# A change to a kernel

A Trainium2 kernel in raw Bass. Each change is traced through the code before it is run; then its result is given, and at the end why.

## The inputs

From the reference program:

~~~python
D_MODEL = 1024
BATCH = 1
SEQ = 256
DEPTH = 2
MEM_LEN = 256
SB_HEADS = 8
SB_HEAD_DIM = 64
SB_WIDTH = SB_HEADS * SB_HEAD_DIM
SB_BLOCK = 128
GDN_HEADS = 4
GDN_HEAD_DIM = 128
GDN_WIDTH = GDN_HEADS * GDN_HEAD_DIM
GDN_CHUNK = 64
CONV_WIDTH = 4
MIX_WIDTH = SB_WIDTH + GDN_WIDTH
OFF_SB = 3 * SB_WIDTH
OFF_GQKV = OFF_SB + 3 * GDN_WIDTH
OFF_GZ = OFF_GQKV + GDN_WIDTH
OFF_GA = OFF_GZ + GDN_HEADS
N_IN = OFF_GA + GDN_HEADS
XATTN_HEADS = 4
XATTN_HEAD_DIM = D_MODEL // XATTN_HEADS
D_FF = 2816
RMS_EPS = 1e-6
L2_EPS = 1e-6
F32 = jnp.float32
HEAD_DIM = 64
ROPE_DIM = HEAD_DIM // 4
ROPE_THETA = 500000.0
Q_BLOCK = 128
NEG_INF = -1e30
POS_BIG = 1e30
MOBA_HEADS = 6
MOBA_BLOCK = 256
MOBA_TOPK = 3
NSA_HEADS = 4
NSA_CMP_LEN = 32
NSA_CMP_STRIDE = 16
NSA_CMP_HIDDEN = 4 * HEAD_DIM
NSA_SLC_BLOCK = 64
NSA_SLC_TOPN = 16
NSA_WINDOW = 512
FOX_HEADS = 6
N_BRANCH = 3
MOBA_W = MOBA_HEADS * HEAD_DIM
NSA_W = NSA_HEADS * HEAD_DIM
FOX_W = FOX_HEADS * HEAD_DIM
def setup_inputs(seed=0):
    out = dict(first_inputs(seed))
    for name, value in second_inputs(seed + 1).items():
        if name != "x":
            out[name + "_2"] = value
    return out
def setup_inputs(seed=0):
    import zlib
    import numpy as np
    out = dict(_drawn_inputs(seed))
    spreads = {}
    factors = {'ffn1_norm': 4.082,
     'sb_out_norm': 3.547,
     'gdn_out_norm': 5.709,
     'xattn_norm': 8.0,
     'mem_norm': 8.0,
     'ffn2_norm': 6.21,
     'norm_g_2': 6.303,
     'b_gate_2': 8.0,
     'moba_qk_g_2': 8.0,
     'nsa_q_g_2': 8.0,
     'nsa_k_g_2': 8.0,
     'fox_qk_g_2': 8.0,
     'cmp_pe_2': 4.578}
    for name, (base, spread) in spreads.items():
        noise = np.random.default_rng([zlib.crc32(name.encode()), seed]).standard_normal(out[name].shape)
        drawn = base * np.exp(spread * noise) if base else spread * noise
        out[name] = jnp.asarray(drawn.astype(out[name].dtype))
    for name, factor in factors.items():
        out[name] = (out[name] * factor).astype(out[name].dtype)
    return out
~~~

## The kernel

This version passes the check below. Parts that the changes do not touch are left out, as marked.

~~~python
from contextlib import ExitStack, contextmanager
import numpy as np
import concourse.bass as bass
from concourse import mybir
F32 = mybir.dt.float32
F32R = mybir.dt.float32r
ALU = mybir.AluOpType
AF = mybir.ActivationFunctionType
AX = mybir.AxisListType.X
P = 128
T = 256
D = 1024
KD = D // P
LAYERS = 2
FF = 2816
KF = FF // P
EPS = 1e-6
UB = 8
UNIT = UB * P
RU, HU = 10, 6
OPEN = 4
ENC_UNITS, DEC_UNITS = 200, 79
UNITS_ALL = LAYERS * (ENC_UNITS + DEC_UNITS)
DEC0 = LAYERS * ENC_UNITS
U_DOWN, U_MIX, U_G, U_K, U_WOUT, U_CROSS, U_XO, U_FFN2 = 44, 66, 78, 94, 110, 118, 126, 134
U_VH, U_FV, U_Z, U_CMP, U_GL, U_UP, U_OUT = 16, 20, 23, 31, 39, 63, 71
SB_HEADS, GH = 8, 4
XH = 4
LEVELS = 7
NH = 4
NCMP = (T - 32) // 16 + 1
TRI = 3 * P
BIG = 1e30
GROUPS = 4
ROPED = (8, 8, 4, 0)
ROPE_GAINS = (((0, 6), (1, 2)), ((1, 4), (2, 4)), ((3, 2), (4, 2)))
# ... lines 37 to 43 stand in the diff
    def __init__(self, **widths):
        self.at, n = {}, 0
        for name, w in widths.items():
            self.at[name] = (n, n + w)
            n += w
        self.n = n
    def __call__(self, table, name):
        a, b = self.at[name]
        return table[:, a:b]
CONST = Columns(ones=P, eps=1, pad=7, ident=P, bones=P, le=P, ge=P, level=LEVELS * P, rot=P, sbn=P, nge=P, nones=P, causal=T,
                cmpn=2 * NCMP, cmpm=2 * NCMP, two8=8, two18=18, two32=32, cos_t=32, sin_t=32, cos_end=NCMP, sin_end=NCMP, pad2=2, final=KD)
FIRST = P + 8
ENC = Columns(g_ffn1=KD, g_mix=KD, g_x=KD, g_mem=KD, g_ffn2=KD, conv=48, g_sb=4, g_gdn=1, alog=GH, dt=GH, wab=KD * 8)
DEC = Columns(g_n=KD, wgf=KD * 18, bgate=24, qkg=16, qkr=80, pe=32, w2k=256, w2v=128, kcg=1, bf=6)
SHARED = dict(qk_full="gu_full", q_full="gu_full", m_sum="down_full", t_full="down_full", f_sum="ab_full",
              qt_full="g_full", fv_part="row_full", fv_full="gcol_full",
              gf_full="os_full", hid_full="f_full", hid_turned="l_full", gl_full="vt_full",
              kc_full="brow_full", vc_full="kt_full", fcol_full="gram_full", kcs_full="kq_full",
              krot_full="xy_full", cs_full="y_full", ct_full="xyt_full", o_part="vn_full", up_full="ks_full",
              m_rstd="ff_e", q="ff_e", f_rstd="ff_e", few="m_sq", xo_hi="m_sq", behind="m_hi", p="m_hi",
              pt="v_sb", f_sq="v_sb", qk_sq="ab", qn="zl", qk_rstd="b_e", masks="l_sb", v="y0", fv="a_sb",
              gf="o_out", gate_e="o_sq", ft="os_out", z_out="ys", hid_s="l_sq",
              hid_e="gz_e", kc_sq="l_ln", vc="l_rstd", forget_hi="dte", kcs_ln="eg", kcs_rstd="yy",
              pc_e="f_out", gl_s="vn", ptc="ss", mg_hi="go_sq", fgain="y", wab="g_r", mx="g_r",
              half_bg="g_r", qk="ff", pn="ff", zs_in="m_ss", xo_lo="m_ss", wgf="m_ss", gg="m_lo", f_var="m_lo",
              f_ss="sp_sb", qk_ss="sp_sb", tok="g_out", rst="gcol", flat="dt", xf="mixed", lf="k_out",
              z_r="rr", gl_e="kb", fcol="kq", kcn="kend", kc="lt", pc_d="qkd", pcn="xt_up",
              nm="x_up", ob="r1", up_out="mix_lo")
FFN_UNITS = 3 * KF
WHOLE = frozenset(DEC0 + l * DEC_UNITS + U_CMP + n for l in range(LAYERS) for n in range(8))
SPLIT = [u for u in range(UNITS_ALL) if u not in WHOLE]
NTH = {u: n for n, u in enumerate(SPLIT)}
class Counts:
    def __init__(self, old=None):
        self.old, self.now = old, {}
    def before(self, path, sig):
        return self.old.now.get((path, sig, "before"), 0)
class Worker:
    def __init__(self, eng, name, sems, counts):
        self.e, self.name, self.sems, self.c = eng, name, sems, counts
        self.stack = [(("all",), None)]
        self.done, self.waited, self.names = [{}], [{}], [{}]
        self.last = None
    @contextmanager
# ... lines 88 to 123 left out
def build_program(nc, counts, arrays, out):
    with ExitStack() as ctx:
# ... lines 126 to 132 left out
        def sems(name):
            if name not in made:
                made[name] = ctx.enter_context(nc.semaphore(name))
            return made[name]
        banks = ctx.enter_context(nc.psum_tensor("bank", [P, 8, 512], F32))
        bank = [banks[:, i, :] for i in range(8)]
# ... lines 139 to 152 left out
        xs = rounded("xs", KD * 2 * T, xs_at)
# ... lines 154 to 194 left out
        af, a_ = parts("a", KF)
# ... lines 196 to 230 left out
        mixf, mix = xf, xs
# ... lines 232 to 293 left out
        def project(pe, w, x, nk, b, tell, each=None, half=2, part=None, ks=None, k0=0, cols=T):
            for j in range(half) if part is None else (part,):
                o = bank[b][:, j * T:(j + 1) * T]
                for k in ks or range(nk):
# ... lines 298 to 304 left out
                    piece = cols if j == 0 and k == 0 else T
                    for c in range(0, T, piece):
                        nc.tensor.matmul(o[:, c:c + piece], wh, lo(x, k0 + k)[:, c:c + piece], start=False, stop=False,
# ... lines 308 to 348 left out
        def first_pair(pe, w, x, b, tell, each='x_lo', made=-KD):
            for ks in (range(6), range(6, KD)):
                for j in range(2):
                    o = bank[b][:, j * T:(j + 1) * T]
                    for k in ks:
                        if pe.new(each, k + 1 + made):
                            pe.e.wait_ge(*pe.need(each, k + 1 + made))
                        wh, wl, first = w.two()
                        last = nc.tensor.matmul(o, wh, hi(x, k), start=j == 0 and k == 0, stop=False,
                            skip_group_check=True)
                        if first:
                            last.then_inc(sems("unit_begun"), 1)
                        nc.tensor.matmul(o, wh, lo(x, k), start=False, stop=False, skip_group_check=True)
                        last = nc.tensor.matmul(o, wl, hi(x, k), start=False, stop=k == KD - 1, skip_group_check=True)
                        if j == 1 and k == KD - 1:
                            last.then_inc(*pe.tell(tell))
        def token_sums(pe, b, wide=True, tall=True, src=None):
            pe.e.wait_ge(*pe.need('x_ss', 0))
            if wide:
                last = nc.tensor.matmul(bank[b][:, 0:T], ones, ssum, start=True, stop=True, skip_group_check=True)
            if tall:
                for t in range(2):
                    last = nc.tensor.matmul(bank[b][:, T + 2 * t:T + 2 * t + 2], ssum[:, t * P:(t + 1) * P],
                        ones[:, 0:2], start=True, stop=True, skip_group_check=True)
            last.then_inc(*pe.tell('x_sum'))
        block = ctx.enter_context(nc.Block())
        @block.sync
        def _(e):
            sp = Worker(e, "sp", sems, counts)
            e.dma_start(hg[:, 0:KD + 2 * T], arrays["x"][:, 0:KD + 2 * T]).then_inc(sems("loaded"), 16)
            e.dma_start(ring[:, 0, UNIT // 2:UNIT], arrays["w"][0][:, UNIT // 2:UNIT]).then_inc(sems("landed0"), 16)
            e.dma_start(ring[:, 1, :], arrays["w"][1]).then_inc(sems("landed1"), 16)
            for k, n, us in ((2, 2, (2, 3)), (4, 4, (4, 5, 6, 7))):
                e.dma_start(h[:, k:k + n, :], arrays["x"][:, KD + k * T:KD + (k + n) * T]).then_inc(
                    sems(f"loaded_x{k}"), 16)
                for u in us:
                    e.dma_start(ring[:, u, :], arrays["w"][u]).then_inc(sems(f"landed{u}"), 16)
            e.dma_start(const[:, 0:FIRST], arrays["const"][:, 0:FIRST]).then_inc(sems("loaded_const"), 16)
            for u in range(OPEN * 2, RU):
                e.dma_start(ring[:, u, :], arrays["w"][u]).then_inc(sems(f"landed{u}"), 16)
            rest = ((enc_par[:, :, :], arrays["enc"]), (const[:, FIRST:], arrays["const"][:, FIRST:]), (mf[:, :, 1, :], arrays["mem"]),
                    (dec_par[:, :, :], arrays["dec"]))
            for u in range(RU, UNITS_ALL):
                if u == 2 * OPEN + 8:
                    for dst, src in rest:
                        e.dma_start(dst, src).then_inc(sems("loaded_rest"), 16)
                if u == ENC_UNITS:
                    e.dma_start(mf[:, :, 1, :], arrays["mem"]).then_inc(sems("mem_again"), 16)
                e.wait_ge(sems("unit_begun"), u - RU + 2)
                e.dma_start(ring[:, u % RU, :], arrays["w"][u]).then_inc(sems(f"landed{u % RU}"), 16)
            done = 5 * (5 * LAYERS - 1)
            for j, (k, n) in enumerate(((0, 2), (2, 2), (4, 2), (6, 1), (7, 1))):
# ... lines 401 to 410 stand in the diff
                    for j in range(2):
                        o = bank[f][:, j * T:(j + 1) * T]
                        wh, wl, first = w.two()
                        last = nc.tensor.matmul(o, wh, hi(xs, k), start=j == 0 and k == 0, stop=False,
# ... lines 415 to 421 stand in the diff
                        last = nc.tensor.matmul(o, wl, hi(xs, k), start=False, stop=k == KD - 1, skip_group_check=True)
                        if j == 1 and k == KD - 1:
# ... lines 424 to 436 stand in the diff
                for b in FFN_BANKS:
                    project(pe, w, a_, KF, b, "down_full", "ff" if b == 5 else None)
        def mixer_pe(pe, w, l):
            with pe.scope("mix"):
                pe.e.wait_ge(sems("loaded_rest"), 64)
                first_pair(pe, w, xs, 0, "qk_full")
                token_sums(pe, 7)
                pe.e.wait_ge(*pe.need('m_ss', 0))
                nc.tensor.matmul(bank[6][:, 0:T], ones, mrstd, start=True, stop=True, skip_group_check=True)
                for t in range(2):
                    last = nc.tensor.matmul(bank[6][:, T + 2 * t:T + 2 * t + 2], mrstd[:, t * P:(t + 1) * P], ones[:, 0:2],
                        start=True, stop=True, skip_group_check=True)
                last.then_inc(*pe.tell('m_sum'))
                project(pe, w, xs, KD, 1, "qk_full")
                pe.e.wait_ge(*pe.need('wab', 1))
                pe.e.wait_ge(*pe.need('m_rstd', 1))
                project_few(pe, xs, wab, 8, 6, "few_full")
                for j in range(2, 4):
                    project(pe, w, xs, KD, j, "qk_full")
                project_tokens(pe, w, xs, 4, 4, 0, "v_full")
                pe.e.wait_ge(*pe.need('x_rstd', 1))
                pe.e.wait_ge(*pe.need('few', 1))
                turn_few(pe, few_ab, C('two8'), 8, 7, "ab_full")
                def scores(p):
                    pe.e.wait_ge(*pe.need('qk', 4))
                    pe.e.wait_ge(*pe.need('behind', 4))
                    b = 2 + p % 2 * 2
                    if p >= 2:
                        pe.e.wait_ge(*pe.need('a_sb', 2 * p - 2))
                    q, k = qT[:, p, :], kT[:, p, :]
                    for c, n in ((0, T), (T, P)):
                        for u in range(2):
                            o = u * 64
                            nc.tensor.matmul(bank[b + u][:, c:c + n], k[o:o + 64, c // 2:c // 2 + P],
                                q[o:o + 64, c // 2:T], start=c == 0, stop=False, skip_group_check=True)
                    for u in range(2):
                        nc.tensor.matmul(bank[b + u][:, 0:TRI], ident_s[:, :], behind_r[:, :], start=False, stop=True,
                            skip_group_check=True).then_inc(*pe.tell('z_full'))
                def sums(i):
                    b, s = 2 + i % 4, spm[:, i % 2, :]
                    pe.e.wait_ge(*pe.need('v_sb', 2))
                    pe.e.wait_ge(*pe.need('sp_sb', i + 1))
                    nc.tensor.matmul(bank[b][:, 0:T], C('nge'), s[:, 0:T], start=False, stop=False,
                        skip_group_check=True)
# ... lines 481 to 497 left out
                for i in range(SB_HEADS + 2):
                    if i < SB_HEADS:
# ... lines 500 to 503 left out
                        project(pe, w, xs, KD, i % 2, "g_full")
# ... lines 505 to 703 left out
        def cross_pe(pe, w):
            with pe.scope("cross"):
                def early_output(j):
                    pe.e.wait_ge(*pe.need('xo_lo', j + 1))
                    for b in CROSS_BANKS[:2]:
# ... lines 709 to 744 left out
                first_pair(pe, w, yx, 0, "q_full")
                token_sums(pe, 6, wide=False)
# ... lines 747 to 770 left out
                for b in CROSS_BANKS[2:]:
                    project(pe, w, xo, KD, b, "w_full", cols=P if b == CROSS_BANKS[2] else T)
        def hybrid_pe(pe, w, l):
            par = dec_par[:, l, :]
            with pe.scope("hybrid"):
# ... lines 776 to 787 left out
                for g in range(GROUPS):
                    b = g % 2 * 2
                    if g == 0:
                        project_tokens(pe, w, xs, b, 4, 0, "qk_full", "x_lo", range(KD - 1), -KD)
                        token_sums(pe, 7)
# ... lines 793 to 799 left out
                        project_tokens(pe, w, xs, b, 4, 0, "qk_full", "x_lo", (KD - 1,), -KD)
                    else:
                        project_tokens(pe, w, xs, b, 4, 0, "qk_full")
                        if g == GROUPS - 1:
                            pe.e.wait_ge(*pe.need('wgf', 1))
                            pe.e.wait_ge(*pe.need('x_rstd', 1))
                            project_few(pe, xs, wgf, 18, 7, "few_full")
                        turn_tokens(g - 1)
                project_tokens(pe, w, xs, 0, 4, 0, "v_full")
                turn_tokens(GROUPS - 1)
                project_tokens(pe, w, xs, 2, 2, 0, "fv_part")
                project_tokens(pe, w, xs, 2, 1, 2 * P, "fv_full")
# ... lines 812 to 814 left out
                for j in range(4):
# ... lines 816 to 819 left out
                    project(pe, w, xs, KD, j % 2, "z_full", cols=T if j else P)
# ... lines 821 to 831 left out
                def filler(n=4):
                    for _ in range(n):
# ... lines 834 to 839 left out
                        project(pe, w, xs, KD, j % 2, "gl_full", part=s // 2, ks=range(s % 2 * 4, s % 2 * 4 + 4))
# ... lines 841 to 972 left out
                for j, b in enumerate(OUT_BANKS):
                    if j < 2:
                        pe.e.wait_ge(*pe.need('gl_e', 11 + j))
                    if j == 0:
                        first_pair(pe, w, mg, b, "w_full", "mg_lo", 0)
# ... lines 978 to 980 left out
        def _(e):
# ... lines 982 to 987 left out
            for l in range(LAYERS):
                with pe.scope("encoder"):
                    ffn_pe(pe, w, begins=l == 0)
# ... lines 991 to 998 left out
        class Ahead:
            def __init__(self, w):
                self.w, self.u = w, 0
            def highs(self, upto):
                for u in range(self.u, min(upto, UNITS_ALL)):
                    if u not in WHOLE:
                        n = NTH[u]
                        s = n % HU
                        self.w.e.wait_ge(sems(f"landed{u % RU}"), 16 * (u // RU + 1))
                        if n >= HU:
                            self.w.e.wait_ge(sems("unit_begun"), SPLIT[n - HU] + 2)
                        nc.scalar.activation(w_hi[:, s * UNIT:(s + 1) * UNIT], ring[:, u % RU, :],
                            AF.Copy).then_inc(sems("w_hi"), 1)
                self.u = max(self.u, upto)
            def ahead(self, u):
                self.highs(u + HU - 1)
        def rsqrt_sums(a, b, dst, dst_t):
            nc.scalar.preload_act_table_set("natural_log_exp_and_others")
            a.e.wait_ge(*a.need('x_sum', 1))
            for t, src in ((dst, bank[b][:, 0:T]), (dst_t, bank[b][:, T:T + 4])):
                if t is not None:
                    nc.scalar.activation(t, src, AF.Ln, bias=C('eps'), scale=1.0 / D).then_inc(*a.tell())
            a.e.wait_ge(*a.own())
            for t, last in ((dst, dst_t is None), (dst_t, True)):
                if t is not None:
                    nc.scalar.activation(t, t, AF.Exp, scale=-0.5).then_inc(*a.tell('x_rstd' if last else None))
        def next_act(a, s, x, gain, units, final=False):
            if final:
                a.e.wait_ge(*a.need('fgain', 0))
            for j in range(4):
                s.ahead(units[j])
                for k in (2 * j, 2 * j + 1):
                    if j == 3 or k % 2 == 0:
                        a.e.wait_ge(*a.need('h', j + 1 if j < 3 else k - 2))
                    nc.scalar.activation(hi(x, k), h[:, k, :], AF.Copy, scale=gain[:, k:k + 1]).then_inc(*a.tell('x_hi'))
                nc.scalar.activation(sq[:, 2 * j:2 * j + 2, :], h[:, 2 * j:2 * j + 2, :],
                    AF.Square).then_inc(*a.tell('x_sq'))
                if final:
                    for k in (2 * j, 2 * j + 1):
                        nc.scalar.activation(sqf[:, k, :], h[:, k, :], AF.Square,
                            scale=C("final")[:, k:k + 1]).then_inc(*a.tell('f_sq'))
        def memory_high(a, l, f):
            if f == 6:
                a.e.wait_ge(*((sems("mem_again"), 16) if l else (sems("loaded_rest"), 64)))
            if 6 <= f < 10:
                j = f - 6
                nc.scalar.activation(sq[:, 2 * j:2 * j + 2, :], mf[:, 2 * j:2 * j + 2, 1, :],
                    AF.Square).then_inc(*a.tell('m_sq'))
            if 10 <= f < 18:
                k = f - 10
                nc.scalar.activation(hi(ms, k), mf[:, k, 1, :], AF.Copy,
# ... lines 1050 to 1056 stand in the diff
                    s.ahead(u0 + 2 * f + 2)
                    a.e.wait_ge(*a.need('g_r', f + 1))
                    e = ebuf[:, f % 5, :]
                    nc.scalar.activation(e, e, AF.Silu).then_inc(*a.tell('ff_e'))
                    if mem is not None:
                        memory_high(a, mem, f)
                next_act(a, s, x, gain, [u0 + U_DOWN + 11 * (j + 1) // 2 for j in range(4)], final)
        def mixer_act(a, s, l):
            u0 = l * ENC_UNITS
            with a.scope("mix"):
                a.e.wait_ge(sems("loaded_rest"), 64)
                s.ahead(u0 + U_MIX + 2)
                rsqrt_sums(a, 7, rstd, rst[:, 0:4])
                a.e.wait_ge(*a.need('m_sum', 1))
                rsqrt(a, mrstd, bank[6][:, 0:T], 1.0 / D, None)
                rsqrt(a, rst[:, 4:8], bank[6][:, T:T + 4], 1.0 / D, "m_rstd")
                s.ahead(u0 + U_MIX + 4)
                a.e.wait_ge(*a.need('few_full', 1))
                nc.scalar.activation(few_ab[0:16, :], bank[6][0:16, :], AF.Copy).then_inc(*a.tell('few'))
                for r, c, scale in ((ident_s[:, :], ident, 1.0), (behind_r[:, 0:P], C('sbn'), 1.0),
                                    (behind_r[:, P:T], C('sbn'), 0.0), (behind_r[:, T:TRI], C('sbn'), 1.0)):
                    nc.scalar.activation(r, c, AF.Copy, scale=scale).then_inc(*a.tell('behind'))
                for j in (3, 4, 6):
                    s.ahead(u0 + U_MIX + 2 * j)
                for t in range(2):
                    a.e.wait_ge(*a.need('v_full', t + 1))
                    nc.scalar.activation(vS[:, t, :], bank[4 + t][:, :], AF.Copy,
                        scale=rst[:, 2 * t:2 * t + 1]).then_inc(*a.tell('v_sb'))
                a.e.wait_ge(*a.need('ab_full', 1))
                for t in range(2):
                    nc.scalar.activation(tiles(ab, 2)[:, t, :], bank[7][:, 8 * t:8 * t + 8], AF.Copy,
                        scale=rst[:, 2 * t:2 * t + 1]).then_inc(*a.tell('ab'))
                a.e.wait_ge(*a.need('zs_in', 2))
                nc.scalar.activation(zl, za, AF.Abs).then_inc(*a.tell())
                a.e.wait_ge(*a.own())
                nc.scalar.activation(zl, zl, AF.Exp, scale=-1.0).then_inc(*a.tell())
                a.e.wait_ge(*a.own())
                nc.scalar.activation(zl, zl, AF.Ln, bias=1.0).then_inc(*a.tell('zl'))
                nc.scalar.activation(ea, ENC(enc_par[:, l, :], 'alog'), AF.Exp).then_inc(*a.tell())
                nc.scalar.activation(tiles(bt, 2), tiles(ab, 2)[:, :, GH:2 * GH], AF.Exp,
                    scale=-1.0).then_inc(*a.tell('b_e'))
                def head(i):
                    u = i % 2
                    a.e.wait_ge(*a.need('z_full', i + 1))
# ... lines 1101 to 1204 left out
        def cross_act(a, s, l):
            u0 = l * ENC_UNITS
            with a.scope("cross"):
# ... lines 1208 to 1240 left out
                next_act(a, s, xs, ENC(enc_par[:, l, :], "g_ffn2"), [u0 + U_XO + n for n in (4, 4, 6, 8)])
        def hybrid_act(a, s, l):
            u0 = DEC0 + l * DEC_UNITS
            with a.scope("hybrid"):
# ... lines 1245 to 1314 left out
                s.highs(u0 + U_GL + 2)
                a.e.wait_ge(*a.need('hid_full', 1))
                nc.scalar.activation(hid_g, bank[5][:, 0:T], AF.Copy).then_inc(*a.tell('hid_s'))
                s.highs(u0 + U_GL + 3)
# ... lines 1319 to 1378 left out
                if l == LAYERS - 1:
                    s.highs(UNITS_ALL)
                else:
                    next_act(a, s, xs, DEC(dec_par[:, l + 1, :], "g_n"), units)
# ... lines 1383 to 1385 left out
        def _(e):
# ... lines 1387 to 1392 left out
            for k in range(KD):
                if k in (2, 4):
                    e.wait_ge(sems(f"loaded_x{k}"), 16)
                nc.scalar.activation(hi(xs, k), h[:, k, :], AF.Copy, scale=gain0[:, k:k + 1]).then_inc(*a.tell('x_hi'))
# ... lines 1397 to 1405 left out
                if k:
                    s.highs(k + 1)
# ... lines 1408 to 1410 left out
            s.highs(2 * OPEN + 4)
            e.wait_ge(sems("loaded_const"), 16)
            for l in range(LAYERS):
                with a.scope("encoder"):
                    u0 = l * ENC_UNITS
                    ffn_act(a, s, u0, xs, ENC(par[l], "g_mix"), mem=l)
                    mixer_act(a, s, l)
                    cross_act(a, s, l)
                    ffn_act(a, s, u0 + U_FFN2, xs, ENC(par[l + 1], "g_ffn1") if l + 1 < LAYERS else fgain,
# ... lines 1420 to 1423 left out
        class Lows:
            def __init__(self, w):
                self.w, self.u = w, 0
            def lows(self, upto):
                for u in range(self.u, min(upto, UNITS_ALL)):
                    if u not in WHOLE:
                        s, r = NTH[u] % HU, u % RU
                        self.w.e.wait_ge(sems("w_hi"), NTH[u] + 1)
                        nc.vector.tensor_tensor(w_lo[:, r * UNIT:(r + 1) * UNIT], ring[:, r, :],
                            w_hi[:, s * UNIT:(s + 1) * UNIT].bitcast(F32), ALU.subtract).then_inc(sems("w_lo"), 1)
                self.u = max(self.u, upto)
            def ahead(self, u):
                self.lows(u + HU - 2)
# ... lines 1437 to 1460 left out
                    y, hk = tiles(bank[b][:, :], 2)[:, k % 2:k % 2 + n, :], h[:, k:k + n, :]
                    if r is not None:
                        t = tmp[:, k % 2:k % 2 + n, :]
                        nc.vector.scalar_tensor_tensor(out=t, in0=y, scalar=scale, in1=repeat(r, n), op0=ALU.mult,
                            op1=ALU.mult).then_inc(*d.tell())
                        d.e.wait_ge(*d.own())
                        nc.vector.tensor_tensor(hk, t, hk, ALU.add).then_inc(*d.tell('h'))
                    else:
                        nc.vector.scalar_tensor_tensor(out=hk, in0=y, scalar=scale, in1=hk, op0=ALU.mult,
                            op1=ALU.add).then_inc(*d.tell('h'))
                if x is not None:
                    for k in (2 * j, 2 * j + 1):
                        low_part(d, x, gain, k)
                    sum_squares(d, j)
            if final:
                d.e.wait_ge(*d.need('f_sq', KD))
                for n in (4, 2):
                    nc.vector.tensor_tensor(sqf[:, 0:n, :], sqf[:, 0:n, :], sqf[:, n:2 * n, :],
                        ALU.add).then_inc(*d.tell())
                    d.e.wait_ge(*d.own())
                nc.vector.tensor_tensor(ssumf, sqf[:, 0, :], sqf[:, 1, :], ALU.add).then_inc(*d.tell('f_ss'))
        def memory_low(d, l, f):
            if f == 11:
                d.e.wait_ge(*d.need('m_sq', 4))
                for n in (4, 2):
                    nc.vector.tensor_tensor(sq[:, 0:n, :], sq[:, 0:n, :], sq[:, n:2 * n, :], ALU.add).then_inc(*d.tell())
                    d.e.wait_ge(*d.own())
                nc.vector.tensor_tensor(mrstd, sq[:, 0, :], sq[:, 1, :], ALU.add).then_inc(*d.tell('m_ss'))
            if 11 <= f < 19:
                k = f - 11
                d.e.wait_ge(*d.need('m_hi', k + 1))
                nc.vector.scalar_tensor_tensor(out=lo(ms, k), in0=mf[:, k, 1, :],
                    scalar=ENC(enc_par[:, l, :], "g_mem")[:, k:k + 1], in1=hi(ms, k).bitcast(F32), op0=ALU.mult,
                    op1=ALU.subtract).then_inc(*d.tell('m_lo'))
        def ffn_dve(d, s, u0, x, gain, final=False, mem=None):
            def scaled(f):
                d.e.wait_ge(*d.need('gu_full', f + 1))
                nc.vector.tensor_tensor(ebuf[:, f % 5, :], bank[f % 5][:, 0:T], rstd, ALU.mult).then_inc(*d.tell('g_r'))
            def silu_mul(f):
                d.e.wait_ge(*d.need('ff_e', f + 1))
                e = ebuf[:, f % 5, :]
                nc.vector.tensor_tensor(e, e, bank[f % 5][:, T:2 * T], ALU.mult).then_inc(*d.tell())
                d.e.wait_ge(*d.own())
                nc.vector.tensor_copy(hi(a_, f), e).then_inc(*d.tell())
# ... lines 1505 to 1511 stand in the diff
                    scaled(f)
                    if f:
                        silu_mul(f - 1)
                    if mem is not None:
                        memory_low(d, mem, f)
                silu_mul(KF - 1)
                next_dve(d, s, FFN_BANKS, "down_full", 0.5, rstd, x, gain,
                    [u0 + U_DOWN + 11 * (j + 1) // 2 for j in range(4)], final)
        def mixer_dve(d, s, l):
            par, u0 = enc_par[:, l, :], l * ENC_UNITS
            with d.scope("mix"):
                d.e.wait_ge(sems("loaded_rest"), 64)
                wf = tiles(ENC(par, 'wab'), KD)
                nc.vector.tensor_copy(tiles(wab[:, :], KD)[:, :, 0:8], wf).then_inc(*d.tell())
                d.e.wait_ge(*d.own())
                nc.vector.tensor_tensor(tiles(wab[:, :], KD)[:, :, 8:16], wf,
                    tiles(wab[:, :], KD)[:, :, 0:8].bitcast(F32), ALU.subtract).then_inc(*d.tell('wab'))
                s.ahead(u0 + U_MIX + 2)
                d.e.wait_ge(*d.need('x_rstd', 1))
                for j in range(4):
                    s.ahead(u0 + U_MIX + 2 * j + 2)
                    d.e.wait_ge(*d.need('qk_full', j + 1))
                    nc.vector.scalar_tensor_tensor(out=(qT if j < 2 else kT)[:, 2 * (j % 2):2 * (j % 2) + 2, :],
                        in0=tiles(bank[j][:, :], 2), scalar=0.125 if j < 2 else 1.0, in1=repeat(rstd, 2), op0=ALU.mult,
                        op1=ALU.mult).then_inc(*d.tell('qk'))
                s.ahead(u0 + U_G)
                d.e.wait_ge(*d.need('ab', 2))
                for t in range(2):
                    nc.vector.tensor_tensor(tiles(za, 2)[:, t, :], tiles(ab, 2)[:, t, 0:GH], ENC(par, 'dt'),
                        ALU.add).then_inc(*d.tell('zs_in'))
                d.e.wait_ge(*d.need('zl', 1))
                nc.vector.scalar_tensor_tensor(out=zl, in0=za, scalar=0.0, in1=zl, op0=ALU.max,
                    op1=ALU.add).then_inc(*d.tell())
                d.e.wait_ge(*d.own())
                d.e.wait_ge(*d.need('b_e', 1))
                for t in range(2):
                    nc.vector.scalar_tensor_tensor(out=tiles(gg, 2)[:, t, :], in0=tiles(zl, 2)[:, t, :], scalar=-1.0,
                        in1=ea, op0=ALU.mult, op1=ALU.mult).then_inc(*d.tell())
                nc.vector.tensor_scalar(bt, bt, 1.0, None, ALU.add).then_inc(*d.tell())
                d.e.wait_ge(*d.own())
                nc.vector.reciprocal(bt, bt).then_inc(*d.tell('gg'))
                def softplus(i):
                    u = i % 2
# ... lines 1555 to 1610 left out
                s.lows(u0 + U_K + 6)
                memory_keys(1)
                s.lows(u0 + U_K + 7)
# ... lines 1614 to 1634 left out
                s.lows(u0 + U_K + 8)
# ... lines 1636 to 1640 left out
                s.lows(u0 + U_K + 9)
                memory_keys(3)
                d.e.wait_ge(*d.need('start', 2))
                for lv in range(LEVELS):
# ... lines 1645 to 1656 left out
                    s.lows(u0 + U_K + 11 + 5 * lv // 4)
                d.e.wait_ge(*d.need('ks_full', 1))
                nc.vector.tensor_tensor(rr[:, 1, :], rr[:, 1, :], bank[4][:, :], ALU.subtract).then_inc(*d.tell('r1'))
                s.lows(u0 + U_WOUT + 6)
# ... lines 1661 to 1673 left out
                s.lows(u0 + U_WOUT + 9)
                next_dve(d, s, MIX_BANKS, "w_full", 1.0, None, yx, ENC(par, "g_x"),
                    [u0 + U_WOUT + n for n in (4, 6, 6, 6)])
        def cross_dve(d, s, l):
            u0 = l * ENC_UNITS
            with d.scope("cross"):
# ... lines 1680 to 1705 left out
                next_dve(d, s, CROSS_BANKS, "w_full", 1.0, None, xs, ENC(enc_par[:, l, :], "g_ffn2"),
                    [u0 + U_XO + n for n in (4, 4, 6, 8)])
        def hybrid_dve(d, w, l):
            par, u0 = dec_par[:, l, :], LAYERS * ENC_UNITS + l * DEC_UNITS
            with d.scope("hybrid"):
# ... lines 1711 to 1730 left out
                for g in range(GROUPS):
# ... lines 1732 to 1737 left out
                    w.lows(u0 + 4 * g + 9)
# ... lines 1739 to 1776 left out
                w.lows(u0 + U_Z)
# ... lines 1778 to 1812 left out
                w.lows(u0 + U_GL + 3)
# ... lines 1814 to 1901 left out
                for m, (j, br, used) in enumerate(UPS):
                    w.lows(u0 + U_UP + used // UB + (HU - 2 if m < 6 else 2))
# ... lines 1904 to 1915 left out
                next_dve(d, w, OUT_BANKS, "w_full", 1.0, None, xs if more else None,
                    DEC(dec_par[:, l + 1, :], "g_n") if more else None, [u0 + U_OUT + 2 * j + 2 for j in range(4)])
        @block.vector
        def _(e):
# ... lines 1920 to 1923 left out
            for k in range(KD):
                low_part(d, xs, gain0, k)
# ... lines 1926 to 1934 left out
                if k:
                    s.lows(k + 1)
            for j in range(4):
                sum_squares(d, j)
            s.lows(2 * OPEN + 4)
            for l in range(LAYERS):
                with d.scope("encoder"):
                    u0 = l * ENC_UNITS
                    ffn_dve(d, s, u0, xs, ENC(par[l], "g_mix"), mem=l)
# ... lines 1944 to 1949 left out
                    ffn_dve(d, s, u0 + U_FFN2, xs, ENC(par[l + 1], "g_ffn1") if l + 1 < LAYERS else fgain,
# ... lines 1951 to 1955 left out
        def _(e):
            g = Worker(e, "pool", sems, counts)
            e.wait_ge(sems("loaded_const"), 16)
# ... lines 1959 to 2038 left out
            rot[p + 8, p] = -1.0
        elif d[p] < 16:
            rot[p - 8, p] = 1.0
    put("rot", rot)
    inv = (f(500000.0) ** (-np.arange(0, 16, 2, dtype=f) / f(16))).astype(f)
    ang = np.arange(T, dtype=f)[None, :] * inv[:, None]
    cos, sin = np.ones((P, T), f), np.zeros((P, T), f)
    for p in range(P):
        if d[p] < 16:
            cos[p], sin[p] = np.cos(ang[d[p] % 8]), np.sin(ang[d[p] % 8])
    for name, v in (("cos_end", cos), ("sin_end", sin)):
        put(name, v.reshape(P, T // 16, 16)[:, 1:, 15])
    by_token = lambda v: v.T.reshape(2, P, 16).transpose(1, 0, 2)
    put("cos_t", by_token(cos[:16]))
    put("sin_t", by_token(np.concatenate([-sin[:8], sin[8:16]], 0)))
    put("final", np.asarray(final_norm).reshape(KD, P).T)
    put("eps", np.full((P, 1), EPS))
    put("pad", np.zeros((P, 7)))
    return c
def per_feature(v):
    return np.asarray(v).reshape(-1, P).T
def pack(cols, **parts):
    return np.concatenate([np.asarray(parts[n]).reshape(P, b - a) for n, (a, b) in cols.at.items()], 1)
def by_tile(w):
    k, n = w.shape
    return w.reshape(k // P, P, n // P, P).transpose(2, 0, 1, 3).reshape(-1, P, P)
def by_row(w):
    k, n = w.shape
    return w.reshape(k // P, P, n // P, P).transpose(0, 2, 1, 3).reshape(-1, P, P)
def pair_first(blocks):
    first = blocks[:2 * KD].reshape(2, KD, P, P)
    return np.concatenate([first[0, :6], first[1, :6], first[0, 6:], first[1, 6:], blocks[2 * KD:]], 0)
def by_feature(blocks):
    first = blocks[:2 * OPEN * KD].reshape(2 * OPEN, KD, P, P).transpose(1, 0, 2, 3).reshape(-1, P, P)
    return np.concatenate([first, blocks[2 * OPEN * KD:]], 0)
def by_head(blocks):
    first = blocks[:4 * KD].reshape(4, KD // 2, 2, P, P).transpose(1, 0, 2, 3, 4).reshape(-1, P, P)
    return np.concatenate([first, blocks[4 * KD:]], 0)
def by_parts(blocks):
    return blocks[[(2 * MIX_BANKS.index(b) + half) * KD + k for banks, ks in MIX_PARTS for k in ks for b in banks
                   for half in range(2)]]
def gate_up(w):
    return np.concatenate([by_tile(w[:, :FF]).reshape(KF, KD, P, P), by_tile(w[:, FF:]).reshape(KF, KD, P, P)],
# ... lines 2082 to 2092 stand in the diff
    out, n = {}, 0
    for name, width in SPLITS.items():
        out[name] = w[:, n:n + width]
        n += width
    return out
def hybrid_blocks(i, l):
    c = columns(i["w_in_2"][l])
    cat = lambda *names: np.concatenate([c[n] for n in names], 1)
    w1 = i["cmp_w1_2"][l].reshape(2, 32, 64, 2, P).transpose(1, 3, 0, 2, 4).reshape(64, P, P)
    up = [by_tile(i[n][l]) for n in ("w_up_moba_2", "w_up_nsa_2", "w_up_fox_2")]
    ups = np.concatenate([up[br][2 * UP_TILES[br][1] * j:2 * UP_TILES[br][1] * (j + 1)] for j, br, _ in UPS], 0)
    qk = cat("mq", "mk", "nq", "ksl", "kw", "fq", "fk", "kc", "vc")
    return [by_row(qk[:, 512 * g:512 * (g + 1)]) for g in range(GROUPS)] + [
            by_row(cat("mv", "vsl", "vw")), by_row(c["fv"][:, 0:256]), by_row(c["fv"][:, 256:384]),
            by_tile(cat("mz", "nz", "fz")), w1, by_tile(c["gl"]), ups, pair_first(by_tile(i["w_out_2"][l]))]
def lay_out(i):
    blocks = [b for l in range(LAYERS) for b in encoder_blocks(i, l)] + [b for l in range(LAYERS) for b in hybrid_blocks(i, l)]
    w = np.concatenate(blocks, 0)
    w = np.ascontiguousarray(w.reshape(UNITS_ALL, UB, P, P).transpose(0, 2, 1, 3).reshape(UNITS_ALL, P, UNIT))
    on_all = lambda v: np.broadcast_to(np.asarray(v), (P, len(v)))
    twice = lambda v: np.concatenate([v, v])[:, None]
    enc, dec = [], []
    for l in range(LAYERS):
        conv = i["conv_w"][l].reshape(4, 12, P).transpose(2, 1, 0)
        wab = i["w_in"][l][:, 3584:3592].reshape(KD, P, 8).transpose(1, 0, 2)
        enc.append(pack(ENC, g_ffn1=per_feature(i["ffn1_norm"][l]), g_mix=per_feature(i["mix_norm"][l]),
                        g_x=per_feature(i["xattn_norm"][l]), g_mem=per_feature(i["mem_norm"][l]),
                        g_ffn2=per_feature(i["ffn2_norm"][l]), conv=conv, g_sb=per_feature(i["sb_out_norm"][l]),
                        g_gdn=per_feature(i["gdn_out_norm"][l]), alog=on_all(i["a_log"][l]), dt=on_all(i["dt_bias"][l]),
                        wab=wab))
        c = columns(i["w_in_2"][l])
        wgf = np.concatenate([c["ng"], c["ff"]], 1).reshape(KD, P, 18).transpose(1, 0, 2)
        m, q, k, x = i["moba_qk_g_2"][l], i["nsa_q_g_2"][l], i["nsa_k_g_2"][l], i["fox_qk_g_2"][l]
        gains = [m[0]] * 3 + [m[1]] * 3 + [q] * 2 + [k[1], k[2]] + [x[0]] * 3 + [x[1]] * 3
        turned = [m[0], m[1], q, k[1], k[2]]
        behind = lambda v: np.concatenate([np.ones_like(v[:16]), v[16:]])
        w2 = i["cmp_w2_2"][l].reshape(2, 2, P, 64)
        dec.append(pack(DEC, g_n=per_feature(i["norm_g_2"][l]), wgf=wgf, bgate=per_feature(i["b_gate_2"][l]),
                        qkg=np.concatenate([twice(behind(v) if n < 10 else v) for n, v in enumerate(gains)], 1),
                        qkr=on_all(np.concatenate([v[:16] for v in turned])),
                        pe=i["cmp_pe_2"][l].transpose(0, 2, 1).reshape(P, 32),
                        w2k=np.concatenate([w2[0], w2[0]], 2).transpose(1, 0, 2), w2v=w2[1].transpose(1, 0, 2),
                        kcg=twice(k[0]), bf=on_all(i["b_f_2"][l])))
    feat = lambda x: x[0].T.reshape(KD, P, T).transpose(1, 0, 2)
# ... lines 2137 to 2152 left out
~~~

## The check

Each version is built for the chip and then run in the instruction-level simulator with its race detector on. The run must end, and the outputs must be finite and agree with the reference within bounds. A version can fail by a data race, a semaphore race, a deadlock, NaN or inf, wrong values, a read of memory that it has not written, or a refusal by the build. The simulator fills memory that was never written with NaN and refuses most reads of bytes that still belong to an earlier tile.

## Change 1, to the kernel above

~~~diff
--- before.py
+++ after.py
@@ -37,7 +37,7 @@
 TURNED = ((0, 1, 2, 3), (4, 5, 6, 7), (8, 9, 10, 11, 12), (13, 14, 15, 16))
 TURNS = [(g, part[i:i + 2]) for g, part in enumerate(TURNED) for i in range(0, len(part), 2)]
 NORM_BANKS = (6, 7, 4, 5)
-FFN_BANKS, MIX_BANKS, CROSS_BANKS, OUT_BANKS = (5, 6, 7, 2), (0, 1, 4, 5), (0, 1, 2, 7), (0, 1, 6, 7)
+FFN_BANKS, MIX_BANKS, CROSS_BANKS, OUT_BANKS = (5, 6, 7, 4), (0, 1, 4, 5), (0, 1, 4, 7), (0, 1, 6, 7)
 MIX_PARTS = ([((0, 1), (k,)) for k in range(4)] + [((4, 5), (k,)) for k in range(4)]
              + [((0, 1), (4, 5)), ((0,), (6, 7)), ((1,), (6, 7)), ((4,), (4, 5, 6, 7)), ((5,), (4, 5, 6, 7))])
 class Columns:
@@ -401,10 +401,10 @@
                 sp.e.wait_ge(*sp.need('h', done + j + 1))
                 e.dma_start(out[:, k:k + n, :], h[:, k:k + n, :]).then_inc(sems("stored"), 16)
             e.wait_ge(sems("stored"), 5 * 16)
-        def opening(pe, w):
+        def opening(pe, w, begins):
             for k in range(KD):
                 pe.e.wait_ge(*pe.need('x_lo', k + 1 - KD))
-                if k == KD - 1:
+                if k == (KD - 1 if begins else 5):
                     pe.e.wait_ge(sems("loaded_const"), 16)
                     token_sums(pe, 5, tall=False)
                 for f in range(OPEN):
@@ -415,7 +415,7 @@
                             skip_group_check=True)
                         if first:
                             last.then_inc(sems("unit_begun"), 1)
-                        piece = P if k == KD - 1 and f == 0 and j == 0 else T
+                        piece = P if k == (KD - 1 if begins else 5) and f == 0 and j == 0 else T
                         for c in range(0, T, piece):
                             nc.tensor.matmul(o[:, c:c + piece], wh, lo(xs, k)[:, c:c + piece], start=False, stop=False,
                                 skip_group_check=True)
@@ -424,13 +424,8 @@
                             last.then_inc(*pe.tell("gu_full"))
         def ffn_pe(pe, w, begins=False):
             with pe.scope("ffn"):
-                if begins:
-                    opening(pe, w)
-                else:
-                    first_pair(pe, w, xs, 0, "gu_full")
-                    pe.e.wait_ge(sems("loaded_const"), 16)
-                    token_sums(pe, 5, tall=False)
-                for f in range(OPEN if begins else 1, KF):
+                opening(pe, w, begins)
+                for f in range(OPEN, KF):
                     if f >= 5:
                         pe.e.wait_ge(*pe.need('ff', f - 4))
                     project(pe, w, xs, KD, f % 5, "gu_full", cols=P if f == 1 else T)
@@ -1050,7 +1045,7 @@
                     scale=ENC(enc_par[:, l, :], "g_mem")[:, k:k + 1]).then_inc(*a.tell('m_hi'))
         def ffn_act(a, s, u0, x, gain, final=False, mem=None):
             with a.scope("ffn"):
-                s.ahead(u0 + 2)
+                s.highs(u0 + 2 * OPEN + 2)
                 rsqrt_sums(a, 5, rstd, None)
                 nc.scalar.preload_act_table_set("silu_and_others")
                 for f in range(KF):
@@ -1505,7 +1500,7 @@
                 d.e.wait_ge(*d.own())
                 nc.vector.tensor_tensor(lo(a_, f), e, hi(a_, f).bitcast(F32), ALU.subtract).then_inc(*d.tell('ff'))
             with d.scope("ffn"):
-                s.ahead(u0 + 2)
+                s.lows(u0 + 2 * OPEN + 2)
                 d.e.wait_ge(*d.need('x_rstd', 1))
                 for f in range(KF):
                     s.ahead(u0 + 2 * f + 2)
@@ -2082,11 +2077,11 @@
                           1).reshape(-1, P, P)
 def encoder_blocks(i, l):
     w, kv = i["w_in"][l], i["xattn_w_kv"][l]
-    return [(pair_first if l else by_feature)(gate_up(i["ffn1_w_in"][l])), by_tile(i["ffn1_w_out"][l]),
+    return [by_feature(gate_up(i["ffn1_w_in"][l])), by_tile(i["ffn1_w_out"][l]),
             pair_first(by_tile(w[:, 0:1024])), by_row(w[:, 1024:1536]), by_tile(w[:, 1536:3584]),
             by_tile(kv[:, 0:D]), by_row(kv[:, D:D + 512]), by_row(kv[:, D + 512:]),
             by_parts(by_tile(i["w_out"][l])), pair_first(by_tile(i["xattn_w_q"][l])), by_head(by_tile(i["xattn_w_o"][l])),
-            pair_first(gate_up(i["ffn2_w_in"][l])), by_tile(i["ffn2_w_out"][l])]
+            by_feature(gate_up(i["ffn2_w_in"][l])), by_tile(i["ffn2_w_out"][l])]
 SPLITS = dict(mq=384, mk=384, mv=384, mz=384, nq=256, kc=64, vc=64, ksl=64, vsl=64, kw=64, vw=64, ng=12, nz=256,
               fq=384, fk=384, fv=384, ff=6, fz=384, gl=3072)
 def columns(w):
~~~

### Trace

1. The hunks in order.
   - Bank tuples: `FFN_BANKS` takes bank 4 for 2 (5,6,7,4); `CROSS_BANKS` takes 4 for 2 (0,1,4,7).
   - `opening` gains `begins`; `token_sums` into bank 5 and the split `lo` matmul move to k=5 when `begins` is false.
   - `ffn_pe` always runs `opening`, then f from 4; `first_pair` for units 0 and 1 is gone.
   - ACT: `s.ahead(u0 + 2)` (highs to u0+7) becomes `s.highs(u0 + 10)`.
   - DVE: `s.ahead(u0 + 2)` (lows to u0+6) becomes `s.lows(u0 + 10)`.
   - Host: `by_feature` packs both FFN input weights in both layers.

2. Weight order. `by_feature` reshapes the first 64 blocks to (8, 8, P, P) and swaps the axes, so unit k holds feature k for f=0..3, j=0,1. `opening` walks k, then f, then j: eight `w.two()` calls per k, one unit exactly. `gate_up` pairs gate and up per f, which matches j. Blocks from 64 on keep their order, and f=4 starts at unit 8. All three FFN calls that used `first_pair` (ffn2 of layer 0, ffn1 of layer 1, ffn2 of layer 1) now get `by_feature`. Consumer and layout agree.

3. Counts. `opening` tells `gu_full` four times, once per f at the last k, and the loop f=4..21 gives 18 more: 22, as before. DVE waits `gu_full` f+1 in the same order. The wait `need('x_lo', k + 1 - KD)` uses the base that `first_pair` used with `made=-KD`. The removed block's `loaded_const` wait and `token_sums` are both inside `opening`.

4. Does opening k=0 write a bank that DVE still reads after cross? It writes banks 0,1,2,3 with `start=j == 0 and k == 0`, while `next_dve` reads 0,1,4,7 for j=0..3. `x_lo` 1 comes after the j=0 read, so bank 0 is free. Bank 1 is read in j=1, and `x_lo` 1 says nothing about that.

5. The weight for k=0 carries the missing order. Unit 134 (`U_FFN2`) needs its low half. The cross units are `U_XO + (4,4,6,8)`, that is 130, 130, 132, 134. `Lows.ahead(u)` is `lows(u + 4)`: j=0 and j=1 stop before unit 134, and j=2 goes up to 136. So the low half of unit 134 is first made in trip j=2. Before it, j=1 tells `h`, ACT waits `h` before making `x_hi`, and `low_part` consumes that high half; the bank 1 read has therefore completed. The bodies of `w.two()` and `low_part`, and the head of `next_dve`, are left out; the printed callers take `wh, wl` together ahead of the high matmul. On that use, k=0 follows the bank 1 read.

6. Banks 4 and 7 are read at j=2 and j=3. `opening` does not touch them. Bank 4 is next written by f=4, after k=7 has waited for the last `x_lo`, which follows the j=3 read. With the old tuple, bank 2 would have been open to a start at k=0; the tuple change removes that.

7. Is bank 4 free inside cross when the third output projection starts? `early_output` waits `xo_lo` j+1, and the projection over all of `xo` comes after it. Scores, sums and head outputs must be read to make `xo`, so their bank reads precede its last low half. The same data path frees banks 2 and 3 for the opening. The attention lines are left out; nothing printed places an unrelated reader in bank 4.

8. FFN followed by FFN (ffn1 of layer 1). The previous scope reads 5,6,7,4 and the opening writes 0..3. Their last readers are f=20 (bank 0), 21 (1), 17 (2) and 18 (3). The down projection of bank 5 waits on `ff` through 22, so all are read before any down output, and the opening comes later still. Down bank 4 follows f=19, also within those 22. `token_sums` writes bank 5 after `x_ss`, hence after DVE's j=0 read of bank 5.

9. Can the k=5 sums deadlock? ACT must finish `highs(u0 + 10)` before reaching `x_sum`. Unit u0+9 uses the slot of u0+3 and waits `unit_begun` >= u0+5. PE has begun units 0..4 before the k=5 sums, giving exactly u0+5. No wait is left over. For `begins`, the earlier `s.highs(2 * OPEN + 4)` makes unit 11, which waits for 5+2=7; the sums remain at k=7, when seven units have begun. Both cases clear.

10. Do units 0..4 exist for PE before those sums? `next_act` at j=3 reaches highs 134+5=139, units 134..138. `next_dve` reaches lows 138, units 134..137. Unit 138's low is the first one made by `s.lows(u0 + 10)`, before `x_rstd` is awaited. It waits only for its high half, so PE can begin unit 4, and ACT can then make u0+9. `x_ss` itself was made in the previous scope. For layer 1 the same arithmetic gives highs to 205 and lows to 204.

11. Ring reuse. Unit u0+9 lands after `unit_begun` >= u0+1, when unit u0-1 has been fully issued and MATMULs complete in program order, as the Trainium skill's TensorE page states. Its low slot is written only after landing and the high copy. High slot u0+3 is overwritten only after unit u0+4 has begun, so its PE reads and its low subtraction are over.

12. First loop trips: at ACT f=0 and 1 the highs are already covered; f=2 asks for units to u0+10, waiting `unit_begun` u0+6, which the opening reaches. PE f=4 uses units 8 and 9, already made. PE f=5 waits `ff` 1 and uses units 10 and 11, made by ACT f=3 (highs to u0+13) and DVE f=3 (lows to u0+12). DVE reaches f=3 through `gu_full` 4, told by the opening. A middle trip, f=10, waits `ff` 6; the last, f=21, waits `ff` 17, unchanged.

13. Accumulation. The first start in each of banks 0..3 clears its bits; j=1 at k=0 has no start and overwrites cleared columns, and later k add. The Trainium skill's PSUM page limits a clear to its own bank, so bank 5's sums leave the four open groups alone. The split in two pieces of 128 columns covers the same 256. `rstd` is rewritten only after `x_sum`, which follows every DVE read of it in the previous scope.

14. Weighing. The riskiest access is opening's k=0 start in bank 1 against `next_dve` j=1; it closes through the low half of unit 134, first made at j=2 by `[u0 + U_XO + n for n in (4, 4, 6, 8)]`. Slot counts meet exactly at u0+5. Residual doubt lies in the omitted `w.two()` and cross lines. The forecast is a pass.

Verdict before the run: it passes the check (chance of passing: 85 in 100).

### Result

The version passed the check. It also gave the right result on a Trainium2 chip.

## Why change 1 passed

A near version failed with a data race:

~~~text
PsumBankConflict: PSUM bank conflict (core 0): PE WRITE(bank) and the earlier DVE READ(bank) both use PSUM bank 2, partitions 0-31, and nothing orders them: the earlier instruction is DVE instruction #457 and engine PE is only synchronized with DVE instructions through #455.
[cut]
~~~

From that version to this one:

~~~diff
--- before.py
+++ after.py
@@ -38,5 +38,5 @@
 TURNS = [(g, part[i:i + 2]) for g, part in enumerate(TURNED) for i in range(0, len(part), 2)]
 NORM_BANKS = (6, 7, 4, 5)
-FFN_BANKS, MIX_BANKS, CROSS_BANKS, OUT_BANKS = (5, 6, 7, 2), (0, 1, 4, 5), (0, 1, 2, 7), (0, 1, 6, 7)
+FFN_BANKS, MIX_BANKS, CROSS_BANKS, OUT_BANKS = (5, 6, 7, 4), (0, 1, 4, 5), (0, 1, 4, 7), (0, 1, 6, 7)
 MIX_PARTS = ([((0, 1), (k,)) for k in range(4)] + [((4, 5), (k,)) for k in range(4)]
              + [((0, 1), (4, 5)), ((0,), (6, 7)), ((1,), (6, 7)), ((4,), (4, 5, 6, 7)), ((5,), (4, 5, 6, 7))])
~~~

The new `opening` starts accumulation in banks 0, 1, 2 and 3 at k = 0 (`start=j == 0 and k == 0`), where `first_pair` started only bank 0. So at k = 0 no bank of 0..3 may still have a pending read by the preceding `next_dve`. The near version kept `(0, 1, 2, 7)` for `CROSS_BANKS` and `(5, 6, 7, 2)` for `FFN_BANKS`, both with bank 2 late in the tuple. Its message says a PE write and an earlier DVE read both use bank 2, and PE is synchronized with DVE only through #455 while the read is #457. The message does not name the scope; likely the read is the residual add of `next_dve` for trip j=2 of cross, and the write is opening's k=0 matmul of f=2.

The tuples `(5, 6, 7, 4)` and `(0, 1, 4, 7)` move that read to bank 4. `opening` does not touch bank 4; PE next writes it at f=4, after `pe.need('x_lo', k + 1 - KD)` at k=7 has required the last low part, which follows all four reads. Bank 1 is read at j=1 and is likely ordered through unit 134's low half, made first in trip j=2. The rule, no unordered access by two engines to one bank × quadrant, is in the message and the Trainium skill's PSUM page.

The trace in hindsight. The forecast was right. Step 6 decided it: "With the old tuple, bank 2 would have been open to a start at k=0; the tuple change removes that." The near version's bank 2 message bears this out. Step 5 closes bank 1; its targets recount correctly (130 + 4 = 134 excludes unit 134, 132 + 4 = 136 includes it), but it rests on the left-out bodies of `w.two()` and `low_part`. Step 7 rests on the left-out attention lines for bank 4 in cross. The pass settles both in the simulator. The count in step 9 holds: unit u0+9 waits for u0+5, and five units have begun before the k=5 sums. Step 12 names one count too high: DVE's f=3 lows need only `gu_full` 3, from `scaled(2)`, since `s.ahead` stands before `scaled(3)`; the opening tells both, so the conclusion stands.

To carry over. When an opening phase starts more PSUM banks at once, check each of them against the preceding phase's evacuation order: a bank read late there needs a wait covering that very read, or must lie outside the opened set.
